# A change to a kernel

A Trainium2 kernel in Tile. Each change is traced through the code before it is run; then its result is given, and at the end why.

## The inputs

From the reference program:

~~~python
D_MODEL = 1024
BATCH = 1
SEQ = 256
DEPTH = 2
D_MIX = D_MODEL
N_ATTN_HEADS = 8
HEAD_DIM = 64
D_ATTN = N_ATTN_HEADS * HEAD_DIM
D_LRU = D_MIX - D_ATTN
N_LRU_BLOCKS = 8
LRU_BLOCK = D_LRU // N_LRU_BLOCKS
CONV_WIDTH = 4
LRU_C = 8.0
DILATED_PATTERNS = ((128, 1), (512, 4), (2048, 16))
N_BUCKETS = 32
MAX_DISTANCE = 2048
D_IN = 3 * D_ATTN + 2 * D_LRU
D_FF_DENSE = 2816
N_EXPERTS = 8
TOP_K = 2
D_FF_EXPERT = 3584
N_DENSE = (DEPTH + 1) // 2
N_MOE = DEPTH // 2
DEEPNORM_ALPHA = (2.0 * DEPTH) ** 0.25
DEEPNORM_BETA = (8.0 * DEPTH) ** -0.25
LN_EPS = 1e-5
RMS_EPS = 1e-6
NEG_INF = -1e30
kernel_name = 'hybrid_rglru_dilated_attn_moe'
f32 = jnp.float32
_drawn_inputs = setup_inputs
def setup_inputs(seed: int = 0) -> dict:
    key = jax.random.key(seed)
    ks = jax.random.split(key, 24)
    nrm = lambda k, shape, scale: jax.random.normal(k, shape, f32) * scale
    a0 = jax.random.uniform(ks[9], (DEPTH, D_LRU), f32, minval=0.9, maxval=0.999)
    s0 = a0 ** (1.0 / LRU_C)
    return {
        'x': nrm(ks[0], (BATCH, SEQ, D_MODEL), 1.0),
        'w_in': nrm(ks[1], (DEPTH, D_MODEL, D_IN), D_MODEL ** -0.5),
        'conv_w': nrm(ks[2], (DEPTH, CONV_WIDTH, 1, D_LRU), CONV_WIDTH ** -0.5),
        'conv_b': nrm(ks[3], (DEPTH, D_LRU), 0.01),
        'w_a': nrm(ks[4], (DEPTH, N_LRU_BLOCKS, LRU_BLOCK, LRU_BLOCK), LRU_BLOCK ** -0.5),
        'b_a': nrm(ks[5], (DEPTH, D_LRU), 0.01),
        'w_x': nrm(ks[6], (DEPTH, N_LRU_BLOCKS, LRU_BLOCK, LRU_BLOCK), LRU_BLOCK ** -0.5),
        'b_x': nrm(ks[7], (DEPTH, D_LRU), 0.01),
        'lru_lambda': jnp.log(s0) - jnp.log1p(-s0),
        'rel_bias': nrm(ks[8], (N_BUCKETS, N_ATTN_HEADS), 0.5),
        'g_attn': 1.0 + nrm(ks[10], (DEPTH, D_ATTN), 0.02),
        'g_lru': 1.0 + nrm(ks[11], (DEPTH, D_LRU), 0.02),
        'w_out': nrm(ks[12], (DEPTH, D_MIX, D_MODEL), D_MIX ** -0.5 * DEEPNORM_BETA),
        'ln1_g': 1.0 + nrm(ks[13], (DEPTH, D_MODEL), 0.02),
        'ln1_b': nrm(ks[14], (DEPTH, D_MODEL), 0.01),
        'ln2_g': 1.0 + nrm(ks[15], (DEPTH, D_MODEL), 0.02),
        'ln2_b': nrm(ks[16], (DEPTH, D_MODEL), 0.01),
        'ffn_w_gate': nrm(ks[17], (N_DENSE, D_MODEL, D_FF_DENSE), D_MODEL ** -0.5),
        'ffn_w_up': nrm(ks[18], (N_DENSE, D_MODEL, D_FF_DENSE), D_MODEL ** -0.5),
        'ffn_w_down': nrm(ks[19], (N_DENSE, D_FF_DENSE, D_MODEL), D_FF_DENSE ** -0.5 * DEEPNORM_BETA),
        'router_w': nrm(ks[20], (N_MOE, D_MODEL, N_EXPERTS), D_MODEL ** -0.5),
        'moe_w_gate': nrm(ks[21], (N_MOE, N_EXPERTS, D_MODEL, D_FF_EXPERT), D_MODEL ** -0.5),
        'moe_w_up': nrm(ks[22], (N_MOE, N_EXPERTS, D_MODEL, D_FF_EXPERT), D_MODEL ** -0.5),
        'moe_w_down': nrm(ks[23], (N_MOE, N_EXPERTS, D_FF_EXPERT, D_MODEL), D_FF_EXPERT ** -0.5 * DEEPNORM_BETA),
    }
def setup_inputs(seed=0):
    import zlib
    import numpy as np
    out = dict(_drawn_inputs(seed))
    spreads = {}
    factors = {'b_a': 22.949, 'b_x': 8.0, 'g_attn': 6.386, 'g_lru': 11.953}
    for name, (base, spread) in spreads.items():
        noise = np.random.default_rng([zlib.crc32(name.encode()), seed]).standard_normal(out[name].shape)
        drawn = base * np.exp(spread * noise) if base else spread * noise
        out[name] = __import__('jax').numpy.asarray(drawn.astype(out[name].dtype))
    for name, factor in factors.items():
        out[name] = (out[name] * factor).astype(out[name].dtype)
    return out
~~~

## The kernel

This version passes the check below. Parts that the changes do not touch are left out, as marked.

~~~python
import math
from contextlib import ExitStack
import concourse.bass as bass
import concourse.tile as tile
from concourse import mybir
from concourse.bass import ds
from concourse._compat import with_exitstack
F32 = mybir.dt.float32
F32R = mybir.dt.float32r
I32 = mybir.dt.int32
AF = mybir.ActivationFunctionType
ALU = mybir.AluOpType
AX = mybir.AxisListType
P = 128
D = 1024
S = 256
H = 8
DA = 512
DIN = 2560
FD = 2816
FE = 3584
E = 8
DEPTH = 2
ALPHA = (2.0 * DEPTH) ** 0.25
LN_EPS = 1e-5
RMS_EPS = 1e-6
GELU_C = math.sqrt(2.0 / math.pi)
KC = D // P
UNSEL = 1024.0
NHI = 4
SLOT = {"wb": 0, "uc": 1, "qT": 2, "kT": 3, "rg": 4, "ig": 5, "av": 6, "th": 7, "gt": 8, "tg": 9,
# ... lines 32 to 34 left out
SEQ = (None, 3, 0, 4, 1, 5, 2, 6)
CAP = (128, 64, 128, 64, 128, 64, 64, 64)
NW_BASE = 5
NW_EXTRA = 4
LOOK = 2
class WeightStream:
    def __init__(self, tc, pool, units):
        self.nc = tc.nc
        self.units = units
        self.loaded = 0
        self.n_hi = 0
        self.n_lo = 0
        self.taken = 0
        self.w = {}
        self.hl = {}
# ... lines 50 to 53 left out
        self.after = {}
        self.lent = None
    def add(self, slots):
        self.free += slots
        self._fill()
    def lend(self, slot):
        self.lent = slot
        self.add([slot])
    def shrink(self, hi, lo):
        self.add([self.ring[kind].pop(0) for kind, n in (("hi", hi), ("lo", lo)) for _ in range(n)])
    def _tile(self, slot, i, kind, dt):
        k, n = self.units[i][1]
        return slot[0].tile([P, k, n], dt, name=f"{kind}{i}", tag=slot[1])
    def _split_tile(self, i, kind):
        slot = self.ring[kind].pop(0)
        self.ring[kind].append(slot)
        return self._tile(slot, i, kind, F32R)
    def _fill(self):
        while self.free and self.loaded < len(self.units):
            self._load()
    def _load(self):
        i = self.loaded
        src, dims, scale, split = self.units[i]
        if callable(src):
# ... lines 78 to 80 left out
        self.w[i] = w
        self.loaded += 1
        if i == 0:
            for j, (a, _) in enumerate(self._parts(i)):
                self.nc.sync.dma_start(w[a], src[a])
                self.first[0](j + 1)
        elif i in (1, len(self.units) - 2, len(self.units) - 1):
            for j, (a, _) in enumerate(self._parts(i)):
                self.nc.sync.dma_start(w[a], src[a] if i == 1 else src[:, :, j])
        else:
# ... lines 91 to 93 left out
    def _parts(self, i):
        _, (k, n), scale, _ = self.units[i]
        if scale is not None:
            return [((slice(None), slice(j, j + 1)), scale[j]) for j in range(2)]
        if i < 2 or i >= len(self.units) - 2:
            m = 4 if i == 0 else 2
            return [((slice(None), slice(j * k // m, (j + 1) * k // m)), None) for j in range(m)]
        return [((slice(None),), None)]
    def _hi(self):
        i = self.n_hi
        while self.loaded <= i:
            self._load()
        w = self.w[i]
# ... lines 107 to 114 left out
        self.hl[i] = [hi]
        self.n_hi += 1
    def _lo(self, engine=None):
        i = self.n_lo
        while self.n_hi <= i:
            self._hi()
        V = engine or self.nc.vector
        w = self.w.pop(i)
        hi = self.hl[i][0]
        lo = self._split_tile(i, "lo")
        for j, (a, sc) in enumerate(self._parts(i)):
            if sc is None:
                V.tensor_tensor(out=lo[a], in0=w[a], in1=hi[a].bitcast(F32), op=ALU.subtract)
# ... lines 128 to 132 left out
        self.hl[i].append(lo)
        self.n_lo += 1
        self._freed(i)
    def _freed(self, i):
        slot = self.owner.pop(i)
        if slot == self.lent:
            self.lent = None
        else:
            self.add([slot])
    def raw(self):
        i = self.taken
        while self.loaded <= i:
            self._load()
        self.taken += 1
        self.ahead()
        return i, self.w.pop(i)
    def done(self, *ids):
        for i in ids:
            self._freed(i)
    def _is_raw(self, i):
        return not self.units[i][3]
    def ahead_hi(self, n=LOOK):
        while self.n_hi < min(len(self.units), self.taken + n):
            if self._is_raw(self.n_hi):
                self.n_hi += 1
            else:
                self._hi()
    def ahead(self, n=LOOK):
        while self.n_lo < min(len(self.units), self.taken + n):
            if self._is_raw(self.n_lo):
                self.n_lo += 1
                self.n_hi = max(self.n_hi, self.n_lo)
            else:
                self._lo()
    def next(self, look=LOOK):
        self.ahead(1)
        i = self.taken
        self.taken += 1
        self.ahead(look)
        return self.hl.pop(i)
@with_exitstack
def trunk(ctx, tc, x, xT, w_in, w_out, prm, wbd, rb, ohc, cst, ln1_g, ln1_b, ln2_g, ln2_b,
          ffn_w_gate, ffn_w_up, ffn_w_down, router_w, moe_w_gate, moe_w_up, moe_w_down, out):
    nc = tc.nc
    V, A, T, G = nc.vector, nc.scalar, nc.tensor, nc.gpsimd
    base = ctx.enter_context(tc.tile_pool(name="base", bufs=1))
    ps = ctx.enter_context(tc.tile_pool(name="ps", bufs=1, space=bass.MemoryType.PSUM))
    dram = ctx.enter_context(tc.tile_pool(name="dram", bufs=1, space=bass.MemoryType.DRAM))
    ctx.enter_context(tc.manual_schedule())
    cnt = [0]
    def sm(shape=None):
        cnt[0] += 1
        t = ps.tile([P, 512], F32, name=f"sm{cnt[0]}", tag="sm", bufs=4)
        if shape:
            t = t.rearrange("p (a b) -> p a b", a=shape)
        return t
    bank_pool = [None, None]
    def banks():
        if bank_pool[0] is not None:
            bank_pool[0].close()
        cnt[0] += 1
        bank_pool[0] = ExitStack()
        bank_pool[1] = bank_pool[0].enter_context(
            tc.tile_pool(name=f"banks{cnt[0]}", bufs=1, space=bass.MemoryType.PSUM, reuse_waits="tile"))
    def halves():
        cnt[0] += 1
        return [bank_pool[1].tile([P, 512], F32, name=f"acc{cnt[0]}_{i}", tag="acc", bufs=4) for i in range(2)]
    def big(shape=None):
        cnt[0] += 1
        t = bank_pool[1].tile([P, 1024], F32, name=f"big{cnt[0]}", tag="big", bufs=2)
        if shape:
            t = t.rearrange("p (a b) -> p a b", a=shape)
        return t
    def mm(o, l, r, first, last):
        T.matmul(o, l, r, start=first, stop=last)
    units = []
    TS = [slice(0, P), slice(P, S)]
    HS = [slice(0, 512), slice(512, 1024)]
    def prm_col(L, i, c):
        j = L * 72 + i * 4 + c
        return prms[:, j:j + 1]
    def ln_col(L, which, gb, k):
        j = L * 72 + 40 + which * 16 + gb * 8 + k
        return prms[:, j:j + 1]
    def unit(src, k, scale=None):
        units.append((src.rearrange("p (k n) -> p k n", k=k), (k, 2048 // k), scale, True))
    def mixer_units(L):
        for i in range(10):
            unit(w_in[L, i], 8 if i < 8 else 4)
        for i, c in enumerate((4, 6, 0, 2)):
            unit(w_out[L, i], 2, [prm_col(L, 8 + (c + j) // 4, (c + j) % 4) for j in range(2)])
    NB = FE // 512
    blocks = [(e, b) for e in range(E) for b in range(NB)]
    expert_id = {0: 0}
    def expert_of(s):
        if s not in expert_id:
            expert_id[s] = nc.values_load(
                idi[0:1, s - 1:s], engines=[mybir.EngineType.SP], min_val=1, max_val=E - 1,
                skip_runtime_bounds_check_because="the ranks of experts 1 to 7 are a permutation of 0 to 6")
        return expert_id[s]
    def moe_unit(w, s, b, half, k):
        def src():
            e = expert_of(s)
            if s == 0:
                return w[e, b, half].rearrange("p (k n) -> p k n", k=k)
            return w[ds(e, 1), b, half].rearrange("o p (k n) -> p (o k) n", k=k)
        units.append((src, (k, 2048 // k), None, CAP[s] == P))
    def all_units():
# ... lines 241 to 247 left out
        mixer_units(1)
        for i, (s, b) in enumerate(blocks):
            for w in (moe_w_gate, moe_w_up):
                for kh in range(2):
                    moe_unit(w, s, b, kh, 4)
            if i > 0:
                for j in range(2):
                    moe_unit(moe_w_down, *blocks[i - 1], j, 2)
        for hf in range(2):
            def src(hf=hf):
                w = moe_w_down[ds(expert_of(E - 1), 1), NB - 1]
                return w.rearrange("o u p (j d) -> p (o u) j d", j=2)[:, :, :, HS[hf]]
            units.append((src, (4, 512), None, False))
    wpool = ctx.enter_context(tc.tile_pool(name="wpool", bufs=1))
    lnp = ctx.enter_context(tc.tile_pool(name="lnp", bufs=1))
    rt = ctx.enter_context(tc.tile_pool(name="rt", bufs=1))
    mx_stack = ExitStack()
    lnq = mx_stack.enter_context(tc.tile_pool(name="lnq", bufs=1))
    mpool = mx_stack.enter_context(tc.tile_pool(name="mpool", bufs=1))
    prms = lnq.tile([P, 144], F32, name="prms")
    all_units()
    U = WeightStream(tc, wpool, units)
    mxp = ctx.enter_context(tc.tile_pool(name="mxp", bufs=1, side="right"))
    xh = mxp.tile([P, KC, S], F32R, name="xh", tag="xh")
    xl = mxp.tile([P, KC, S], F32R, name="xl", tag="xl")
    ax = mxp.tile([P, 2, D], F32, name="ax", tag="ax")
    csts = base.tile([P, 384], F32, name="csts")
# ... lines 275 to 277 left out
    setup = mpool.tile([P, 1024], F32, name="setup", tag=f"m4_{SLOT['setup']}")
# ... lines 279 to 282 left out
    trir = base.tile([P, P], F32R, name="trir")
    onesr = base.tile([P, P], F32R, name="onesr")
    ones = base.tile([P, 2], F32, name="ones")
    mhalf = base.tile([P, 1], F32, name="mhalf")
    V.memset(ones, 1.0)
    V.memset(mhalf, -0.5)
    V.tensor_scalar(onesr, ones[:, 0:1].to_broadcast([P, P]), 1.0, None, op0=ALU.mult)
    bias_t = mxp.tile([P, H, S], F32, name="bias_t", tag="bias_t")
    rw = lnq.tile([P, KC, E], F32, name="rw")
    def row_bcast(v):
        return bass.AP(tensor=v.tensor, offset=v.offset, ap=[[0, P], [1, D]])
    def ln_params(g, b, L):
        tg = lnq.tile([P, D], F32, name=f"lng{cnt[0]}", tag="lng")
        tb = lnq.tile([P, D], F32, name=f"lnb{cnt[0]}", tag="lnb")
        cnt[0] += 1
        nc.sync.dma_start(tg, row_bcast(g[L]))
        nc.sync.dma_start(tb, row_bcast(b[L]))
        return tg, tb
    def rsqrt(o, ms, eps, scale):
        V.tensor_scalar(o, ms, scale, eps, op0=ALU.mult, op1=ALU.add)
        G.tensor_tensor(out=o, in0=o, in1=mhalf, op=ALU.pow)
    class LayerNorm:
        def __init__(self, r, gb, o):
            self.r, self.gb, self.o = r, gb, o
            self.st = lnp.tile([P, 2, 6], F32, name=f"st{cnt[0]}", tag="st", bufs=2)
            self.mv = lnp.tile([P, 2], F32, name=f"mv{cnt[0]}", tag="mv", bufs=2)
            cnt[0] += 1
        def stats(self, hf):
            V.bn_stats(self.st[:, hf, :], self.r[:, HS[hf]])
        def apply(self):
            r, mv = self.r, self.mv
            V.bn_aggr(mv, self.st)
            rsqrt(mv[:, 1:2], mv[:, 1:2], LN_EPS, 1.0)
            for n in HS:
                V.scalar_tensor_tensor(r[:, n], r[:, n], mv[:, 0:1], self.gb[0][:, n],
                                       op0=ALU.subtract, op1=ALU.mult)
            for n in HS:
                V.scalar_tensor_tensor(self.o[:, n], r[:, n], mv[:, 1:2], self.gb[1][:, n],
                                       op0=ALU.mult, op1=ALU.add)
    def transpose_x(y, q, emit):
        p = sm(4)
        for j in range(4):
            k = q * 4 + j
            T.transpose(p[:, j, :], y[:, k * P:(k + 1) * P], ident)
        emit(slice(q * 4, q * 4 + 4), p)
    def run(mms, between={}):
        for i, m in enumerate(mms):
            if i in between:
                between[i]()
            mm(*m)
    xt = [rt.tile([P, D], F32, name=f"xt{t}") for t in range(2)]
    nsp8 = base.tile([P, 2, 4], F32, name="nsp8")
    for i in range(max(SLOT.values()) + 1):
        mpool.tile([P, 1024], F32, name=f"m4_{i}", tag=f"m4_{i}")
    xTs = [mpool.tile([P, 4, S], F32, name=f"xT{j}", tag=f"m4_{SLOT[f'xT{j}']}") for j in range(2)]
    ev = base.tile([P, 2, 4], F32, name="ev")
    zv = base.tile([P, 2, 4], F32, name="zv")
    z2 = base.tile([P, 2, 4], F32, name="z2")
    sr = base.tile([P, 2, 4], F32, name="sr")
    def x_part(j):
        return xTs[j // 2][:, j % 2 * 2:j % 2 * 2 + 2, :]
    def x_load(j):
        if j < 4:
            nc.sync.dma_start(x_part(j), xT[:, j * 2:j * 2 + 2, :])
    xs = [0, 0]
    def x_split(part):
        j = xs[part]
        xs[part] += 1
        if j < 4:
            a = slice(j * 2, j * 2 + 2)
            if part == 0:
                A.activation(xh[:, a, :], x_part(j), AF.Copy)
            else:
                V.tensor_tensor(out=xl[:, a, :], in0=x_part(j), in1=xh[:, a, :].bitcast(F32), op=ALU.subtract)
    warm = onesr[:, None, :].to_broadcast([P, 4, P])
    def keep_warm(n, p):
        for _ in range(n):
            mm(p[:, 0:512], onesr, warm, True, True)
    def bias_loads():
        nc.sync.dma_start(prms, prm)
        nc.sync.dma_start(rbs, rb)
        nc.sync.dma_start(ohs, ohc)
    def small_loads():
        nc.sync.dma_start(csts, cst[:, 0:384])
        nc.sync.dma_start(tri, cst[:, 384:512])
        nc.sync.dma_start(rw, router_w[0].rearrange("(k p) e -> p k e", p=P))
    U.first = (x_load, x_split)
    U.after = {2: bias_loads, 3: small_loads}
    keep_warm(9, sm())
    x_load(0)
    x_split(0)
    x_split(1)
    U.ahead()
    def softplus():
        lam = prms.rearrange("p (l n) -> p l n", l=2)[:, :, 28:32]
        G.tensor_scalar(ev, lam, -1.0, 0.0, op0=ALU.mult, op1=ALU.max)
        G.tensor_scalar(zv, lam, 1.0, 0.0, op0=ALU.mult, op1=ALU.max)
        G.tensor_tensor(out=ev, in0=ev, in1=zv, op=ALU.add)
        A.activation(ev, ev, AF.Exp, scale=-1.0)
        G.tensor_scalar(zv, ev, 2.0, None, op0=ALU.add)
        V.reciprocal(z2, zv)
# ... lines 384 to 389 left out
        G.tensor_tensor(out=sr, in0=sr, in1=zv, op=ALU.mult)
        G.tensor_scalar(ev, lam, -1.0, 0.0, op0=ALU.mult, op1=ALU.max)
        G.tensor_scalar(sr, sr, 2.0, None, op0=ALU.mult)
        G.tensor_tensor(out=sr, in0=sr, in1=ev, op=ALU.add)
        G.tensor_scalar(nsp8, sr, -8.0, None, op0=ALU.mult)
    rwg = lnq.tile([P, KC, E], F32, name="rwg")
    rwb = lnq.tile([P, E], F32, name="rwb")
    setup2 = mpool.tile([P, 1024], F32, name="setup2", tag=f"m4_{SLOT['P10']}")
    ones_f = setup2[:, 0:P]
    rwt = setup2[:, P:P + KC * E].rearrange("p (k e) -> p k e", k=KC)
    def router_setup():
        def col(gb):
            return prms[:, 112 + gb * 8:120 + gb * 8, None].to_broadcast([P, KC, E])
        G.tensor_tensor(out=rwg, in0=rw, in1=col(0), op=ALU.mult)
        G.tensor_tensor(out=rwt, in0=rw, in1=col(1), op=ALU.mult)
    def router_bias():
        V.tensor_reduce(out=rwb, in_=rwt.rearrange("p k e -> p e k"), op=ALU.add, axis=AX.X)
        p = sm()
        mm(p[:, 0:E], ones_f, rwb, True, True)
        V.tensor_copy(rwb, p[:, 0:E])
    def bias_setup():
# ... lines 411 to 414 left out
        vd = dram.tile([H, 384], F32, name="vd")
        vr = dram.tile([P, H, 384], F32, name="vr")
# ... lines 417 to 422 left out
    def proj_unit(p, w, o):
        wh, wl = w
        for c in range(2):
            cs = slice(c * P, (c + 1) * P)
            for kh in range(2):
                ks = range(kh * 4, kh * 4 + 4)
                for k in ks:
                    mm(p[:, c, o], wh[:, k, cs], xh[:, k, o], k == 0, False)
                    mm(p[:, c, o], wh[:, k, cs], xl[:, k, o], False, False)
                for k in ks:
                    mm(p[:, c, o], wl[:, k, cs], xh[:, k, o], False, k == KC - 1)
    def project():
        p = sm(2)
        proj_unit(p, U.next(), slice(0, S))
        return p
# ... lines 438 to 456 left out
    def transpose_pair(src):
        p = sm(2)
        for c in range(2):
            for t in range(2):
                T.transpose(p[:, c, TS[t]], src(t, c), ident)
        return p
    def down_mm(acc, first, last, lh, ll, wh, wl):
        for hf in range(2):
            mm(acc[hf], lh, wh[:, HS[hf]], first, False)
            mm(acc[hf], lh, wl[:, HS[hf]], False, False)
        for hf in range(2):
            mm(acc[hf], ll, wh[:, HS[hf]], False, last)
    def mixer(L, pool, prev):
        def mt(shape, name, dt=F32):
            if name in SLOT:
                return pool.tile(shape, dt, name=f"{name}_{L}", tag=f"m4_{SLOT[name]}")
            m2 = math.prod(shape[1:]) == 512
            if m2:
                return pool.tile(shape, dt, name=f"{name}_{L}", tag="m2", bufs=NM2)
            return lnp.tile(shape, dt, name=f"{name}_{L}", tag=name)
# ... lines 477 to 481 left out
        def conv(j, p):
            for c in range(2):
                cc = 2 * j + c
                A.activation(uc[:, cc, :], p(c), AF.Identity, scale=prm_col(L, 3, cc), bias=prm_col(L, 4, cc))
            for c in range(2):
                cc = 2 * j + c
                for w, sh in ((2, 1), (1, 2), (0, 3)):
                    V.scalar_tensor_tensor(uc[:, cc, sh:], p(c)[:, :S - sh], prm_col(L, w, cc), uc[:, cc, sh:],
                                           op0=ALU.mult, op1=ALU.add)
        def project_to(dst, j, scale):
            p = project()
            A.activation(dst[:, 2 * j:2 * j + 2, :], p, AF.Copy, scale=scale)
# ... lines 494 to 539 left out
        V.tensor_tensor(out=rg, in0=av, in1=av, op=ALU.mult)
        V.scalar_tensor_tensor(th, rg, 1.0, th, op0=ALU.add, op1=ALU.mult)
        V.tensor_tensor(out=ig, in0=ig, in1=uc, op=ALU.mult)
        project_to(kT, 1, 1.0)
        A.activation(th, th, AF.Sqrt, scale=-0.25)
        V.tensor_tensor(out=ig, in0=ig, in1=th, op=ALU.mult)
# ... lines 546 to 549 left out
        def project_gate(j):
            p = project()
            o = slice(2 * j, 2 * j + 2)
            A.activation(gt[:, o, :], p, AF.Copy)
            A.activation(tg[:, o, :], p, AF.Square)
# ... lines 555 to 558 left out
        Z = mt([P, 2, H], "Z")
# ... lines 560 to 569 left out
        def exps(par):
            for t, Pt in enumerate((P0[par], P1[par])):
                for c in range(4):
                    h = 2 * c + par
                    A.activation(Pt[:, c, :], Pt[:, c, :], AF.Exp, bias=mx[:, t, par, c:c + 1],
                                 accum_out=Z[:, t, h:h + 1])
# ... lines 576 to 590 left out
        V.tensor_scalar(tg, tg, 0.044715, 1.0, op0=ALU.mult, op1=ALU.add)
        V.tensor_tensor(out=tg, in0=tg, in1=gt, op=ALU.mult)
        A.activation(tg, tg, AF.Tanh, scale=GELU_C)
        V.scalar_tensor_tensor(gt, tg, 1.0, gt, op0=ALU.add, op1=ALU.mult)
        V.tensor_tensor(out=gt, in0=gt, in1=uc, op=ALU.mult)
# ... lines 596 to 615 left out
        V.tensor_tensor(out=Ll, in0=gt, in1=Lh.bitcast(F32), op=ALU.subtract)
# ... lines 617 to 633 left out
        def out_l(u, mid=None):
            wh, wl = U.next(2)
            for t in range(2):
                if t and mid:
                    mid()
                if u == 0:
                    pl[t] = big(2)
                p = pl[t]
                for j in range(2):
                    c = 2 * u + j
                    down_mm((p[:, 0, :], p[:, 1, :]), c == 0, c == 3, Lh[:, c, TS[t]], Ll[:, c, TS[t]],
                            wh[:, j, :], wl[:, j, :])
        def out_r(t):
            V.scalar_tensor_tensor(r[t], pl[t].rearrange("p a b -> p (a b)"), rl[:, t:t + 1], r[t],
                                   op0=ALU.mult, op1=ALU.add)
# ... lines 649 to 660 left out
        O = mt([P, 2, H, 64], "O")
# ... lines 662 to 677 left out
        def o_transposes(t):
            q = sm(4)
            for c in range(4):
                T.transpose(q[:, c, :], Of[t][:, c * P:(c + 1) * P], ident)
            oT.append(q)
# ... lines 683 to 693 left out
        def mms(t, hf):
            p = pas[t][hf] = sm()
            n = HS[hf]
            m = []
            for c in range(4):
                wh, wl = wA[c // 2]
                m.append((p, Ah[:, c, TS[t]], wh[:, c % 2, n], c == 0, False))
                m.append((p, Ah[:, c, TS[t]], wl[:, c % 2, n], False, False))
            for c in range(4):
                m.append((p, Al[:, c, TS[t]], wA[c // 2][0][:, c % 2, n], False, c == 3))
            return m
        def add(t, hf, aside=False):
            n = HS[hf]
            if aside:
                q = mt([P, 512], "aside")
                A.activation(q, pas[t][hf], AF.Copy, scale=ra[:, t:t + 1])
                G.tensor_tensor(out=r[t][:, n], in0=r[t][:, n], in1=q, op=ALU.add)
            else:
                V.scalar_tensor_tensor(r[t][:, n], pas[t][hf], ra[:, t:t + 1], r[t][:, n], op0=ALU.mult, op1=ALU.add)
        return mms, add, gb
    def dense(pool, prev):
        nfp = FD // 256
        n_split = [0]
        def split(src):
            hhl = pool.tile([P, 2, 2, S], F32R, name=f"hhl{cnt[0]}", tag=f"m4_{4 + n_split[0] % 4}")
            cnt[0] += 1
            n_split[0] += 1
            A.activation(hhl[:, 0], src, AF.Copy)
            V.tensor_tensor(out=hhl[:, 1], in0=src, in1=hhl[:, 0].bitcast(F32), op=ALU.subtract)
            return hhl
        def glu(pg, pu):
            sg = pool.tile([P, 2, S], F32, name=f"sg{cnt[0]}", tag="m2", bufs=NM2)
            A.activation(sg, pg, AF.Silu)
            V.tensor_tensor(out=sg, in0=sg, in1=pu, op=ALU.mult)
            return split(sg)
        def down(fp, t, w, hhl):
            for j in range(2):
                down_mm(acc[t], fp == 0 and j == 0, fp == nfp - 1 and j == 1,
                        hhl[:, 0, j, TS[t]], hhl[:, 1, j, TS[t]], w[0][:, j, :], w[1][:, j, :])
        px = first_projects(prev)
# ... lines 734 to 736 left out
        sg = pool.tile([P, 2, S], F32, name="sgx", tag="m2", bufs=NM2)
        for t in range(2):
            A.activation(sg[:, t, :], px[t][:, 0, :], AF.Silu)
            V.tensor_tensor(out=sg[:, t, :], in0=sg[:, t, :], in1=px[t][:, 1, :], op=ALU.mult)
        for fp in range(1, nfp):
# ... lines 742 to 745 left out
            if fp == nfp - 1:
                U.ahead(3)
            hcur = glu(pg, pu)
            if fp < nfp - 1:
                w = U.next()
                for t in range(2):
                    down(fp - 1, t, w, hprev)
            hprev, hold = hcur, hprev
        U._lo(G)
        w = [U.next(1), U.next(0)]
        hh = [hold, hprev]
        def part(t, hf, i):
            n = HS[hf]
            h, (wh, wl) = hh[i], w[i]
            m = []
            for c in range(2):
                m.append((acc[t][hf], h[:, 0, c, TS[t]], wh[:, c, n], False, False))
                m.append((acc[t][hf], h[:, 0, c, TS[t]], wl[:, c, n], False, False))
            for c in range(2):
                m.append((acc[t][hf], h[:, 1, c, TS[t]], wh[:, c, n], False, i == 1 and c == 1))
            return m
        def mms(t, hf):
            if t == 0:
                return (part(0, 0, 0) + part(0, 1, 0) if hf == 0 else []) + part(0, hf, 1)
            return part(t, hf, 0) + part(t, hf, 1)
        def add(t, hf, aside=False):
            n = HS[hf]
            if aside:
                q = pool.tile([P, 512], F32, name="aside", tag="m2", bufs=NM2)
                A.activation(q, acc[t][hf], AF.Copy)
                G.tensor_tensor(out=ax[:, t, n], in0=ax[:, t, n], in1=q, op=ALU.add)
            else:
                V.tensor_tensor(out=ax[:, t, n], in0=ax[:, t, n], in1=acc[t][hf], op=ALU.add)
# ... lines 779 to 781 left out
    def x_emit(t, later=None):
        def emit(a, p):
            h = xh[:, a, TS[t]]
            A.activation(h, p, AF.Copy)
            def low():
                V.tensor_tensor(out=xl[:, a, TS[t]], in0=p, in1=h.bitcast(F32), op=ALU.subtract)
            if later is None:
                low()
            else:
                later.append(low)
        return emit
    def scaled(t):
        G.tensor_scalar(ax[:, t, :], xt[t], ALPHA, None, op0=ALU.mult)
    def boundary(f):
# ... lines 796 to 802 left out
        run(mms(1, 0))
        add(1, 0, True)
        ln[1].stats(0)
        later = []
# ... lines 807 to 814 left out
        def rest():
            U.ahead(2)
            scaled(1)
        return [lambda: transpose_x(xt[1], 0, x_emit(1)), lambda: transpose_x(xt[1], 1, x_emit(1)), rest]
# ... lines 819 to 821 left out
    xf = [mpool.tile([P, 4, S], F32, name=f"xf{q}", tag=f"m4_{SLOT[f'xf{q}']}") for q in range(2)]
    def xf_emit(t):
        def emit(a, p):
            A.activation(xf[a.start // 4][:, :, TS[t]], p, AF.Copy)
        return emit
    mms, add, gb = f
    ln = [LayerNorm(ax[:, t, :], gb, xt[t]) for t in range(2)]
    def center(t):
        mv = ln[t].mv
        V.bn_aggr(mv, ln[t].st)
        V.tensor_scalar(ax[:, t, HS[0]], ax[:, t, HS[0]], mv[:, 0:1], None, op0=ALU.subtract)
        rsqrt(mv[:, 1:2], mv[:, 1:2], LN_EPS, 1.0)
        V.tensor_scalar(ax[:, t, HS[1]], ax[:, t, HS[1]], mv[:, 0:1], None, op0=ALU.subtract)
    def normalise(t):
        for n in HS:
            V.scalar_tensor_tensor(xt[t][:, n], ax[:, t, n], ln[t].mv[:, 1:2], gb[0][:, n],
                                   op0=ALU.mult, op1=ALU.mult)
            G.tensor_tensor(out=xt[t][:, n], in0=xt[t][:, n], in1=gb[1][:, n], op=ALU.add)
    lg = rt.tile([P, 2, E], F32, name="lg")
    cmp = lnq.tile([P, 2, E, 2, E], F32, name="cmp")
    rank = rt.tile([P, 2, E], F32, name="rank")
    sel = rt.tile([P, 2, E], F32R, name="sel")
    def logits(t):
        p = sm()
        for k in range(KC):
            mm(p[:, 0:E], xf[k // 4][:, k % 4, TS[t]], rwg[:, k, :], k == 0, k == KC - 1)
        return p
    def select(t, p):
        V.scalar_tensor_tensor(lg[:, t, :], p[:, 0:E], ln[t].mv[:, 1:2], rwb, op0=ALU.mult, op1=ALU.add)
        le = lg[:, t, :, None].to_broadcast([P, E, E])
        lj = lg[:, t, None, :].to_broadcast([P, E, E])
        c = cmp[:, t]
        V.tensor_tensor(out=c[:, :, 0, :], in0=lj, in1=le, op=ALU.is_equal)
        V.tensor_tensor(out=c[:, :, 0, :], in0=c[:, :, 0, :], in1=jmask[:, t], op=ALU.mult)
        V.tensor_tensor(out=c[:, :, 1, :], in0=lj, in1=le, op=ALU.is_gt)
        V.tensor_reduce(out=rank[:, t, :], in_=c.rearrange("p e a j -> p e (a j)"), op=ALU.add, axis=AX.X)
        V.tensor_scalar(sel[:, t, :], rank[:, t, :], 1.5, None, op0=ALU.is_lt)
    for hf in range(2):
        run(mms(0, hf))
# ... lines 861 to 885 left out
    ep = moe_stack.enter_context(tc.tile_pool(name="ep", bufs=1, reuse_waits="tile"))
    U.add([(ring_stack.enter_context(tc.tile_pool(name=f"wx{j}", bufs=1, side="right", reuse_waits="tile")), "w")
           for j in range(NW_EXTRA)])
    U.lend((mxp, "ax"))
    pr = rt.tile([P, 2, E], F32, name="pr")
    pos = rt.tile([P, 2, E], F32, name="pos")
    mxl = rt.tile([P, 2], F32, name="mxl")
    zs = rt.tile([P, 2], F32, name="zs")
    nmean = rt.tile([P, 2], F32, name="nmean")
    cntf = rt.tile([P, 1], F32, name="cntf")
    cnti = rt.tile([1, 1], I32, name="cnti")
    cnt8 = ep.tile([P, E], F32, name="cnt8")
    cap8 = ep.tile([P, E], F32, name="cap8")
    rank7 = ep.tile([P, E - 1], F32, name="rank7")
    cmp7 = ep.tile([P, E - 1, 2, E - 1], F32, name="cmp7")
    perm = ep.tile([P, E - 1, E - 1], F32, name="perm")
    tmp7 = ep.tile([P, E - 1, E - 1], F32, name="tmp7")
    id7 = ep.tile([P, E - 1], F32, name="id7")
    posq = ep.tile([P, 2, E], F32, name="posq")
    prq = ep.tile([P, 2, E], F32, name="prq")
    idi = ep.tile([1, E - 1], I32, name="idi")
    pp = sm()
    mm(pp[:, 0:2 * E], trir, sel.rearrange("p t e -> p (t e)"), True, False)
    mm(pp[:, E:2 * E], onesr, sel[:, 0, :], False, True)
    keep_warm(3, halves()[0])
    V.tensor_copy(pos, pp[:, 0:2 * E].rearrange("p (t e) -> p t e", t=2))
    selv = sel.bitcast(F32)
    def one_hot(pool, posc, name, T=P, bufs=1):
        oh = pool.tile([P, 2, P // T, T], F32, name=name, tag="oh", bufs=bufs)
        for t in range(2):
            V.tensor_scalar(oh[:, t], iota[:, None, 0:T].to_broadcast([P, P // T, T]), posc(t), None,
                            op0=ALU.is_equal)
        return oh
    def gather(oh, dst, T=P):
        n = 512 // T
        for q in range(KC // n):
            p = sm()[:, 0:n * T].rearrange("p (a b) -> p a b", a=n)
            for j in range(n):
                k = q * n + j
                for t in range(2):
                    mm(p[:, j, :], xt[t][:, k * P:(k + 1) * P], oh[:, t, 0, :], t == 0, t == 1)
            dst(slice(q * n, q * n + n), p)
    def transposed_one_hot(pool, oh, name):
        p = sm()
        for t in range(2):
            T.transpose(p[:, t * P:(t + 1) * P], oh[:, t].rearrange("p c n -> p (c n)"), ident)
        oht = pool.tile([P, 2, P], F32R, name=name, tag="oht")
        V.tensor_copy(oht, p[:, 0:2 * P].rearrange("p (t n) -> p t n", t=2))
        return oht
    def y_split(pool, a, name, tags=("y0", "y1")):
        if tags is None:
            y = pool.tile([P, 2, 512], F32R, name=name, tag="g", bufs=3)
            y = [y[:, i, :] for i in range(2)]
        else:
            y = [pool.tile([P, 512], F32R, name=f"{name}{i}", tag=tags[i]) for i in range(2)]
        A.activation(y[0], a, AF.Copy)
        V.tensor_tensor(out=y[1], in0=a, in1=y[0].bitcast(F32), op=ALU.subtract)
        return y
    def combine(oht, y, hf, prc):
        for t in range(2):
            p = sm()
            mm(p, oht[:, t, :], y[0], True, False)
            mm(p, oht[:, t, :], y[1], False, True)
            V.scalar_tensor_tensor(ax[:, t, HS[hf]], p, prc(t), ax[:, t, HS[hf]], op0=ALU.mult, op1=ALU.add)
    st = {}
    ohe = {}
    def expert_one_hot(s):
        ohe[s] = one_hot(ep, lambda t: (pos if s == 0 else posq)[:, t, s:s + 1], f"oh{s}", CAP[s], 2)
    def start_expert(s):
        wide = CAP[s] == P
        g = [ep.tile([P, KC, CAP[s]], F32R if wide else F32, name=f"g{s}_{i}", tag="g", bufs=3)
             for i in range(1 + wide)]
        def dst(a, p):
            A.activation(g[0][:, a, :], p, AF.Copy)
            if wide:
                V.tensor_tensor(out=g[1][:, a, :], in0=p, in1=g[0][:, a, :].bitcast(F32), op=ALU.subtract)
        gather(ohe[s], dst, CAP[s])
        st[s] = g
    def moe_project(s, g, between=None):
        T_ = CAP[s]
        C = P // T_
        n = 512 // C
        p = sm()[:, 0:n]
        for kh in range(2):
            if C == 1:
                wh, wl = U.next()
            else:
                i, w = U.raw()
            if kh == 1 and between is not None:
                between()
            for k in range(4):
                kk = kh * 4 + k
                if C == 1:
                    mm(p, g[0][:, kk, :], wh[:, k, :], kk == 0, False)
                    mm(p, g[0][:, kk, :], wl[:, k, :], False, False)
                    mm(p, g[1][:, kk, :], wh[:, k, :], False, kk == KC - 1)
                    continue
                for c in range(C):
                    mm(p[c * T_:(c + 1) * T_, :], g[0][:, kk, :], w[:, k, c * n:(c + 1) * n], kk == 0, kk == KC - 1)
            if C > 1:
                U.done(i)
        return p
    acc = {}
    def transpose_block(s, b, h):
        nj = 4 * CAP[s] // P
        wide = CAP[s] == P
        p = sm(4)
        for j in range(nj):
            T.transpose(p[:, j, :], h[:, j * P:(j + 1) * P], ident)
        ht = [ep.tile([P, nj, P], F32R if wide else F32, name=f"ht{s}_{b}_{i}", tag=f"ht{i}") for i in range(1 + wide)]
        A.activation(ht[0], p[:, 0:nj, :], AF.Copy)
        if wide:
            V.tensor_tensor(out=ht[1], in0=p, in1=ht[0].bitcast(F32), op=ALU.subtract)
        return ht
    def down_block(s, b, ht):
        if b == 0:
            acc[s] = halves()
        a = acc[s]
        T_ = CAP[s]
        C = P // T_
        if C == 1:
            for u in range(2):
                wh, wl = U.next()
                for j in range(2):
                    c = u * 2 + j
                    first, last = b == 0 and c == 0, b == NB - 1 and c == 3
                    for hf in range(2):
                        mm(a[hf], ht[0][:, c, :], wh[:, j, HS[hf]], first, False)
                        mm(a[hf], ht[0][:, c, :], wl[:, j, HS[hf]], False, False)
                    for hf in range(2):
                        mm(a[hf], ht[1][:, c, :], wh[:, j, HS[hf]], False, last)
            return
        (i0, w0), (i1, w1) = U.raw(), U.raw()
        for j in range(2):
            for hf in range(2):
                for c, w in enumerate((w0, w1)):
                    r = slice(c * T_, (c + 1) * T_)
                    mm(a[hf][r], ht[0][:, j, r], w[:, j, HS[hf]], b == 0 and j == 0, b == NB - 1 and j == 1)
        U.done(i0, i1)
    def finish_expert(s):
        oht = transposed_one_hot(ep, ohe[s], f"oht{s}")
        for hf in range(2):
            y = y_split(ep, acc[s][hf], f"y{s}_{hf}_")
            yield
            combine(oht, y, hf, lambda t: prq[:, t, s:s + 1])
    expert_one_hot(0)
    U.ahead(3)
    V.tensor_reduce(out=mxl, in_=lg, op=ALU.max, axis=AX.X, negate=True)
    for t in range(2):
        A.activation(pr[:, t, :], lg[:, t, :], AF.Exp, bias=mxl[:, t:t + 1])
    A.activation(zs, mxl, AF.Silu)
    start_expert(0)
    def route_weights():
        pc = sm()
        for t in range(2):
            mm(pc[:, 0:E], onesr, sel[:, t, :], t == 0, t == 1)
        V.tensor_copy(cnt8, pc[:, 0:E])
        n = E - 1
        le = cnt8[:, 1:E, None].to_broadcast([P, n, n])
        lj = cnt8[:, None, 1:E].to_broadcast([P, n, n])
        V.tensor_tensor(out=cmp7[:, :, 0, :], in0=lj, in1=le, op=ALU.is_equal)
        V.tensor_tensor(out=cmp7[:, :, 0, :], in0=cmp7[:, :, 0, :], in1=jmask[:, 0, 1:E, 1:E], op=ALU.mult)
        V.tensor_tensor(out=cmp7[:, :, 1, :], in0=lj, in1=le, op=ALU.is_gt)
        V.tensor_reduce(out=rank7, in_=cmp7.rearrange("p e a j -> p e (a j)"), op=ALU.add, axis=AX.X)
        for s in range(1, E):
            V.tensor_scalar(perm[:, s - 1, :], rank7, float(SEQ[s]), None, op0=ALU.is_equal)
        V.tensor_scalar(id7, iota[:, 1:E], UNSEL, None, op0=ALU.add)
        V.tensor_tensor(out=tmp7, in0=perm, in1=id7[:, None, :].to_broadcast([P, n, n]), op=ALU.mult)
        V.tensor_reduce(out=id7, in_=tmp7, op=ALU.add, axis=AX.X)
        V.tensor_copy(idi, id7[0:1, :])
        V.tensor_tensor(out=pr, in0=pr, in1=selv, op=ALU.mult)
        V.tensor_reduce(out=zs, in_=pr, op=ALU.add, axis=AX.X)
        V.reciprocal(zs, zs)
        V.tensor_tensor(out=pr, in0=pr, in1=zs[:, :, None].to_broadcast([P, 2, E]), op=ALU.mult)
        for src, dst in ((pos, posq), (pr, prq)):
            V.tensor_copy(dst[:, :, 0:1], src[:, :, 0:1])
            for t in range(2):
                V.tensor_tensor(out=tmp7, in0=perm, in1=src[:, t, None, 1:E].to_broadcast([P, n, n]), op=ALU.mult)
                V.tensor_reduce(out=dst[:, t, 1:E], in_=tmp7, op=ALU.add, axis=AX.X)
        V.memset(cap8[:, 0:1], float(CAP[0]))
        V.tensor_scalar(cap8[:, 1:E], perm[:, 0, :], float(CAP[1]), None, op0=ALU.mult)
        for s in range(2, E):
            V.scalar_tensor_tensor(cap8[:, 1:E], perm[:, s - 1, :], float(CAP[s]), cap8[:, 1:E],
                                   op0=ALU.mult, op1=ALU.add)
        V.tensor_tensor(out=cnt8, in0=cnt8, in1=cap8, op=ALU.subtract)
        V.tensor_reduce(out=cntf, in_=cnt8, op=ALU.max, axis=AX.X)
        V.tensor_scalar(cnti, cntf[0:1, 0:1], 0.0, None, op0=ALU.max)
    pend = None
    for s, b in blocks:
        g = st[s]
        hts = []
        pg = moe_project(s, g, None if pend is None else lambda: hts.append(transpose_block(*pend)))
        n = 512 * CAP[s] // P
        h = ep.tile([P, n], F32, name=f"h{s}_{b}", tag="h")
        A.activation(h, pg, AF.Silu)
        if (s, b) == (0, 0):
            route_weights()
        if s == 1 and b == 0:
            assert U.lent is None
            ax = mxp.tile([P, 2, D], F32, name="axm", tag="ax")
            for t in range(2):
                scaled(t)
        if b == 1 and s > 0:
            next(fin)
        pu = moe_project(s, g)
        V.tensor_tensor(out=h, in0=h, in1=pu, op=ALU.mult)
        if b == NB - 1 and s + 1 < E:
            start_expert(s + 1)
        if pend is not None:
            down_block(*pend[0:2], hts[0])
            if b == 1 and s > 0:
                next(fin, None)
            if b == 0:
                fin = finish_expert(s - 1)
                next(fin)
        if b == 2 and s + 1 < E:
            expert_one_hot(s + 1)
        if (s, b) == (E - 1, 3):
            oht_last = transposed_one_hot(ep, ohe[E - 1], f"oht{E - 1}")
        pend = (s, b, h)
    gbt = wpool.tile([P, 2, D], F32, name="gb2", tag=next(tag for pool, tag in U.free if pool is wpool))
    nc.sync.dma_start(gbt[:, 0, :], row_bcast(ln2_g[1]))
    nc.sync.dma_start(gbt[:, 1, :], row_bcast(ln2_b[1]))
    ht = transpose_block(*pend)[0]
    def last_down(hf, w, js):
        for j in js:
            for c in range(2):
                r = slice(c * 64, c * 64 + 64)
                mm(acc[E - 1][hf][r], ht[:, j, r], w[:, 2 * j + c, :], False, j == 1)
    def last_split(hf):
        return y_split(ep, acc[E - 1][hf], f"y{E - 1}_{hf}_", (("y0", "y1"), None)[hf])
    def last_combine(hf, y):
        combine(oht_last, y, hf, lambda t: prq[:, t, E - 1:E])
# ... lines 1119 to 1126 left out
    with tc.If(mc > 0):
        V.tensor_tensor(out=pos, in0=pos, in1=cap8[:, None, :].to_broadcast([P, 2, E]), op=ALU.subtract)
        with tc.For_i(0, E, 1) as e:
            oacc = halves()
            for rnd in range(2):
                with tc.tile_pool(name=f"ov{rnd}", bufs=1) as ov, tc.tile_pool(name=f"ow{rnd}", bufs=2) as ow:
                    pc = ov.tile([P, 2], F32, name=f"pc{rnd}")
                    wc = ov.tile([P, 2], F32, name=f"wc{rnd}")
                    for src, dst in ((pos, pc), (pr, wc)):
                        V.tensor_copy(dst[:, :, None], src[:, :, ds(e, 1)])
                    if rnd:
                        V.tensor_scalar(pc, pc, -float(P), None, op0=ALU.add)
                    oh = one_hot(ov, lambda t: pc[:, t:t + 1], f"oho{rnd}")
                    gx = ov.tile([P, KC, P], F32, name=f"gx{rnd}")
                    def dst(a, p):
                        A.activation(gx[:, a, :], p, AF.Copy)
                    gather(oh, dst)
                    for b in range(NB):
                        pgu = []
                        for w in (moe_w_gate, moe_w_up):
                            p = sm()
                            for kh in range(2):
                                wt = ow.tile([P, 4, 512], F32, name=f"wo{cnt[0]}", tag="wo")
# ... lines 1150 to 1154 left out
                        h = ov.tile([P, 512], F32, name=f"ho{rnd}_{b}", tag="ho")
                        A.activation(h, pgu[0], AF.Silu)
                        V.tensor_tensor(out=h, in0=h, in1=pgu[1], op=ALU.mult)
                        p = sm(4)
                        for j in range(4):
                            T.transpose(p[:, j, :], h[:, j * P:(j + 1) * P], ident)
                        hT = ov.tile([P, 4, P], F32, name=f"hT{rnd}_{b}", tag="hT")
                        A.activation(hT, p, AF.Copy)
                        for u in range(2):
                            wt = ow.tile([P, 2, D], F32, name=f"wd{rnd}_{b}_{u}", tag="wo")
                            nc.sync.dma_start(wt, moe_w_down[ds(e, 1), b, u].rearrange("o p (k d) -> p (o k) d", k=2))
                            for j in range(2):
                                c = u * 2 + j
                                for hf in range(2):
                                    mm(oacc[hf], hT[:, c, :], wt[:, j, hf * 512:(hf + 1) * 512],
                                       b == 0 and c == 0, b == NB - 1 and c == 3)
                    oht = transposed_one_hot(ov, oh, f"ohto{rnd}")
                    for hf in range(2):
# ... lines 1173 to 1178 left out
    for t in range(2):
# ... lines 1180 to 1184 left out
        for n in HS:
            A.activation(xt[t][:, n], ax[:, t, n], AF.Identity, bias=nmean[:, t:t + 1])
    for t in range(2):
        for n in HS:
# ... lines 1189 to 1194 left out
_NAMES = ["x", "xT", "w_in", "w_out", "prm", "wbd", "rb", "ohc", "cst", "ln1_g", "ln1_b", "ln2_g", "ln2_b",
          "ffn_w_gate", "ffn_w_up", "ffn_w_down", "router_w", "moe_w_gate", "moe_w_up", "moe_w_down"]
def _layout(i):
# ... lines 1198 to 1203 left out
    def cblk(w, c0, n):
        k = w.shape[0] // P
        return w[:, c0:c0 + n].reshape(k, P, n).transpose(1, 0, 2).reshape(P, k * n)
    def rblk(w, r0, n):
        return w[r0:r0 + n * P].reshape(n, P, -1).transpose(1, 0, 2).reshape(P, -1)
# ... lines 1209 to 1223 left out
    def cols(v):
        return v.reshape(-1, 4, P).transpose(2, 0, 1).reshape(P, -1)
    prm = []
    for L in range(DEPTH):
# ... lines 1228 to 1230 left out
        prm += [a[n][L].reshape(KC, P).T for n in ("ln1_g", "ln1_b", "ln2_g", "ln2_b")]
    r["prm"] = np.ascontiguousarray(np.concatenate(prm, axis=1))
    wbd = np.zeros((DEPTH, P, 2, 4, P), f)
    for g, n in enumerate(("w_a", "w_x")):
        for c in range(4):
            for s in range(2):
# ... lines 1237 to 1257 left out
    cst[:, 256:384] = np.tile((np.arange(8)[None] < np.arange(8)[:, None]).reshape(1, 64), 2)
    r["cst"] = cst
    return r
def kernel(**inputs):
# ... lines 1262 to 1265 left out
    data = _layout({k: np.asarray(v) for k, v in inputs.items()})
    arrays, args = {}, []
    for name in _NAMES:
        v = data[name]
        arrays[f"in_{name}_dram"] = v
        args.append(nc.dram_tensor(f"in_{name}_dram", v.shape, mybir.dt.from_np(v.dtype), kind="ExternalInput").ap())
    args.append(nc.dram_tensor("out_0_dram", (S, D), F32, kind="ExternalOutput").ap())
# ... lines 1273 to 1277 left out
~~~

## The check

Each version is built for the chip and then run in the instruction-level simulator with its race detector on. The run must end, and the outputs must be finite and agree with the reference within bounds. A version can fail by a data race, a semaphore race, a deadlock, NaN or inf, wrong values, a read of memory that it has not written, or a refusal by the build. The simulator fills memory that was never written with NaN and refuses most reads of bytes that still belong to an earlier tile. Tile gives a tile its slot at its first write; tiles of one tag take their slots in the order in which the code first writes them, while other ready work may be reordered; a deadlock over slots is found when the kernel is built.

## Change 1, to the kernel above

~~~diff
--- before.py
+++ after.py
@@ -222,7 +222,9 @@
         for i, c in enumerate((4, 6, 0, 2)):
             unit(w_out[L, i], 2, [prm_col(L, 8 + (c + j) // 4, (c + j) % 4) for j in range(2)])
     NB = FE // 512
-    blocks = [(e, b) for e in range(E) for b in range(NB)]
+    blocks = [(0, 0), (0, 1), (0, 2), (1, 0), (1, 1)]
+    blocks += [x for b in range(3, NB) for x in ((0, b), (1, b - 1))] + [(1, NB - 1)]
+    blocks += [(s, b) for s in range(2, E) for b in range(NB)]
     expert_id = {0: 0}
     def expert_of(s):
         if s not in expert_id:
@@ -907,6 +909,9 @@
     pp = sm()
     mm(pp[:, 0:2 * E], trir, sel.rearrange("p t e -> p (t e)"), True, False)
     mm(pp[:, E:2 * E], onesr, sel[:, 0, :], False, True)
+    pc = sm()
+    for t in range(2):
+        mm(pc[:, 0:E], onesr, sel[:, t, :], t == 0, t == 1)
     keep_warm(3, halves()[0])
     V.tensor_copy(pos, pp[:, 0:2 * E].rearrange("p (t e) -> p t e", t=2))
     selv = sel.bitcast(F32)
@@ -1028,17 +1033,7 @@
             y = y_split(ep, acc[s][hf], f"y{s}_{hf}_")
             yield
             combine(oht, y, hf, lambda t: prq[:, t, s:s + 1])
-    expert_one_hot(0)
-    U.ahead(3)
-    V.tensor_reduce(out=mxl, in_=lg, op=ALU.max, axis=AX.X, negate=True)
-    for t in range(2):
-        A.activation(pr[:, t, :], lg[:, t, :], AF.Exp, bias=mxl[:, t:t + 1])
-    A.activation(zs, mxl, AF.Silu)
-    start_expert(0)
-    def route_weights():
-        pc = sm()
-        for t in range(2):
-            mm(pc[:, 0:E], onesr, sel[:, t, :], t == 0, t == 1)
+    def route_ranks():
         V.tensor_copy(cnt8, pc[:, 0:E])
         n = E - 1
         le = cnt8[:, 1:E, None].to_broadcast([P, n, n])
@@ -1053,6 +1048,16 @@
         V.tensor_tensor(out=tmp7, in0=perm, in1=id7[:, None, :].to_broadcast([P, n, n]), op=ALU.mult)
         V.tensor_reduce(out=id7, in_=tmp7, op=ALU.add, axis=AX.X)
         V.tensor_copy(idi, id7[0:1, :])
+    expert_one_hot(0)
+    V.tensor_reduce(out=mxl, in_=lg, op=ALU.max, axis=AX.X, negate=True)
+    route_ranks()
+    U.ahead(3)
+    for t in range(2):
+        A.activation(pr[:, t, :], lg[:, t, :], AF.Exp, bias=mxl[:, t:t + 1])
+    A.activation(zs, mxl, AF.Silu)
+    start_expert(0)
+    def route_experts():
+        n = E - 1
         V.tensor_tensor(out=pr, in0=pr, in1=selv, op=ALU.mult)
         V.tensor_reduce(out=zs, in_=pr, op=ALU.add, axis=AX.X)
         V.reciprocal(zs, zs)
@@ -1071,35 +1076,35 @@
         V.tensor_reduce(out=cntf, in_=cnt8, op=ALU.max, axis=AX.X)
         V.tensor_scalar(cnti, cntf[0:1, 0:1], 0.0, None, op0=ALU.max)
     pend = None
-    for s, b in blocks:
+    fin = iter(())
+    hot = {(0, 1): 1, (1, NB - 2): 2, **{(s, 2): s + 1 for s in range(2, E - 1)}}
+    for i, (s, b) in enumerate(blocks):
         g = st[s]
         hts = []
         pg = moe_project(s, g, None if pend is None else lambda: hts.append(transpose_block(*pend)))
         n = 512 * CAP[s] // P
         h = ep.tile([P, n], F32, name=f"h{s}_{b}", tag="h")
         A.activation(h, pg, AF.Silu)
-        if (s, b) == (0, 0):
-            route_weights()
-        if s == 1 and b == 0:
+        if i == 0:
+            route_experts()
+        if (s, b) == (1, 0):
             assert U.lent is None
             ax = mxp.tile([P, 2, D], F32, name="axm", tag="ax")
             for t in range(2):
                 scaled(t)
-        if b == 1 and s > 0:
-            next(fin)
+        next(fin, None)
         pu = moe_project(s, g)
         V.tensor_tensor(out=h, in0=h, in1=pu, op=ALU.mult)
-        if b == NB - 1 and s + 1 < E:
-            start_expert(s + 1)
+        if i + 1 < len(blocks) and blocks[i + 1][1] == 0:
+            start_expert(blocks[i + 1][0])
         if pend is not None:
             down_block(*pend[0:2], hts[0])
-            if b == 1 and s > 0:
-                next(fin, None)
-            if b == 0:
-                fin = finish_expert(s - 1)
+            next(fin, None)
+            if pend[1] == NB - 1:
+                fin = finish_expert(pend[0])
                 next(fin)
-        if b == 2 and s + 1 < E:
-            expert_one_hot(s + 1)
+        if (s, b) in hot:
+            expert_one_hot(hot[s, b])
         if (s, b) == (E - 1, 3):
             oht_last = transposed_one_hot(ep, ohe[E - 1], f"oht{E - 1}")
         pend = (s, b, h)
~~~

### Trace

1. The hunks, in order.
   - `blocks`: the order of expert and block pairs, which also orders `units` in `all_units`.
   - `pc = sm()` with two matmuls moves ahead of `keep_warm` (tag "sm", 4 banks; `sel`, `onesr`).
   - `route_weights` is cut into `route_ranks` (cnt8, cmp7, rank7, perm, id7, tmp7, idi) and `route_experts` (pr, zs, posq, prq, cap8, cnt8, cntf, cnti). `route_ranks` runs before `U.ahead(3)`, `route_experts` in the first block.
   - Main loop: `fin = iter(())`, `hot`, the test for `start_expert`, the test for `finish_expert`, the place of the `axm` allocation. Tags "g" (3), "oh" (2), "oht", "y0", "y1", "h", "ht0", "ht1", "acc" (4 banks) and the lent slot are touched.

2. The list by hand, with NB = 3584 // 512 = 7: (0,0) (0,1) (0,2) (1,0) (1,1) (0,3) (1,2) (0,4) (1,3) (0,5) (1,4) (0,6) (1,5) (1,6) (2,0) and so on to (7,6). Each of 56 pairs appears once: expert 0 has b = 0..2 and 3..6, expert 1 has 0, 1, 2..5 and 6. Each expert still meets b = 0 first and b = 6 last, which the start and stop flags in `down_block` need.

3. Do the units match their consumption? `all_units` emits, per block, two gate units, two up units, then for i > 0 two down units of `blocks[i - 1]`. The loop calls `moe_project` twice and then `down_block(*pend[0:2], ...)`, with `pend` the previous entry of the same list. The split flag is `CAP[s] == P` for that unit's own s, and `U.next()` or `U.raw()` is chosen by the same CAP. At (1,0) the sequence is four raw units followed by two split ones for the down of (0,2), and both sides agree.

4. Mixed raw and split units in the stream. In `ahead`, a raw unit gives `self.n_lo += 1` and `self.n_hi = max(self.n_hi, self.n_lo)`, so `_lo` never meets a raw unit at `n_hi`. `next` runs `self.ahead(1)` and then `ahead(look)`: at most the unit in use and two more are split, the same maximum as a run of consecutive split units. `raw` holds at most two slots in `down_block`, given back by `U.done(i0, i1)`. No larger ring demand arises from mixing.

5. When is the first dynamic id read? `expert_of(1)` reads `idi[0:1, 0:1]`, and the first expert-1 unit is now MoE unit 4 + 6 + 6 = 16, against 4·7 + 2·6 = 40 before. If a load reached unit 16 before `idi` was written, the read would fail. The `idi` write is `V.tensor_copy(idi, id7[0:1, :])` in `route_ranks`, before `U.ahead(3)`. Earlier loads come from `U.add` and `U.lend`: five base slots, four extra and one lent hold ten raw tiles, and units already split give back a slot each. With a lookahead of two or three splits that reaches about 13 loaded units. The calls in the omitted lines, and any slots from `shrink`, are unseen. The printed count stays below 17, so no failure follows from it, but this margin is thinner than before. Every load after `route_ranks` has `idi` written earlier in program order.

6. Does `assert U.lent is None` still hold at (1,0), now loop index 3? At the assert, `taken` has advanced by 4 + 6 + 6 + 2 = 18 MoE units. The lent slot is filled at once by `_fill` in `lend`, with a unit below 16 by step 5. Units 0 to 15 are expert 0's split units, whose `_lo` ends with `self._freed(i)`, which sets `self.lent = None`. All were split before being taken, so the assert holds. `axm` is then first written by `scaled(t)`, after all reads of the lent tile have been emitted. The first reader of the new `ax` is `combine` at (1,6), later.

7. `pc` in PSUM. Allocations on "sm" are `pp`, then `pc`; both are read (`V.tensor_copy(pos, ...)`, `V.tensor_copy(cnt8, pc[:, 0:E])`) before any further `sm()` call, because `keep_warm` uses `halves()` and `expert_one_hot(0)` takes no PSUM. The two matmuls have flags True/False and False/True in `pc`'s own bank. Per the Trainium skill's PSUM page, the first flag clears bits over its own bank and quadrants only, so `pp` is not disturbed. The later `pc = ov.tile(...)` rebinds the closure name, but `route_ranks` was called long before.

8. The split routing function. `route_ranks` reads `cnt8`, `jmask`, `iota`, all written by then; it writes `perm` and `idi`. `route_experts` redefines `n = E - 1` and uses `pr`, `selv`, `zs`, `pos`, `perm`, `tmp7`, `cnt8`, none of which is a local of the other half. `pr` gets its Exp before `start_expert(0)`. `zs` gets Silu of `mxl` and is then overwritten by the reduction, ordered by Tile as before. `tmp7` reuse stays on the Vector engine after `id7` is reduced. DVE operands are SBUF except `pc`, a legal single PSUM input.

9. Tag "g", three slots. Expert 0 takes two (CAP 128, wide), expert 1 takes one (CAP 64). `start_expert(1)` fires at (0,2), since `blocks[3][1] == 0`. All three are live until (0,6), and no fourth is written before (1,6). At (1,6) the next block is (2,0), and `start_expert(2)` comes after both projections of (1,6), expert 1's last reads; expert 0's last reads were at (0,6). The slots are reusable without a cycle.

10. Tag "oh", two slots. `oh1` is made at (0,1), after `posq` is written in iteration 0, and read at (0,2). `oh2` is made at (1,5), taking `oh0`'s slot. Is `oh0` still to be read? At (1,5) `pend` is (0,6), so `pend[1] == NB - 1` creates `finish_expert(0)` and `next(fin)` emits `transposed_one_hot(ep, ohe[0], ...)` before the `hot` line. That is the last read of `oh0`. `oh3` at (2,2) follows `finish_expert(1)` at (2,0). Keys (2,2) to (6,2) supply experts 3 to 7, each before its start at b = 6.

11. The generator, three resumptions. For expert 0: created and stepped at (1,5) (oht, y of hf 0); first `next(fin, None)` in (1,6) does combine hf 0 and y of hf 1; the second does combine hf 1 and ends. At (2,0) the exhausted generator returns None, and `fin` is replaced by `finish_expert(1)` after `down_block`. For s ≥ 2 the steps fall at b = 0 and b = 1, as before. "oht", "y0" and "y1" never overlap two live owners; `oht_last` at (7,3) follows expert 6's finish at (7,1).

12. Accumulators. The `keep_warm` bank is one; only the written half claims a slot. acc[0] takes two more at index 1 and acc[1] two at index 4, the fourth bank and the released warm one. Four banks hold both open experts, each expert in its own banks, so no start flag of one clears the other's bits. acc[2] is written at (2,1), after acc[0]'s last y at (1,6). Its four "acc" banks plus four "sm" banks make eight, unchanged.

13. "h", "ht0", "ht1" and "sm" in the loop. The transposes of `pend` are emitted inside the gate projection, before the new `h` is written, and `ht` is consumed in the same iteration. Shapes now alternate (512 and 256 columns) from (1,1) to (1,5), on tags already sized to the larger. `pg` is read by Silu after at most one more `sm()`, and `pu` at once, so four banks suffice.

14. Weighing. No slot cycle, unwritten read or wrong pairing was found. The riskiest new access is the read of `idi` for unit 16; it closes on `V.tensor_copy(idi, id7[0:1, :])` emitted before `U.ahead(3)`, with the prefetch depth before it partly in unseen lines. The "oh" reuse closes on the `finish_expert` call preceding the `hot` line, the "acc" reuse on that generator's next step in (1,6). The forecast is that the version will pass.

Verdict before the run: it passes the check (chance of passing: 86 in 100).

### Result

The version passed the check. It also gave the right result on a Trainium2 chip.

## Why change 1 passed

A near version read memory that it had not written, or went out of bounds:

~~~text
RuntimeError: Attempt to read data for sbuf tensor idi_3903 (id: 359) accessed memory that's potentially conflicting with
  - lng92_3056 (line 297, id: 263)
~~~

From that version to this one:

~~~diff
--- before.py
+++ after.py
@@ -1051,6 +1051,4 @@
     expert_one_hot(0)
     V.tensor_reduce(out=mxl, in_=lg, op=ALU.max, axis=AX.X, negate=True)
-    U.ahead(2)
-    print("STATE", U.loaded, U.n_hi, U.n_lo, U.taken)
     route_ranks()
     U.ahead(3)
~~~

The new `blocks` list brings expert 1 forward. Its first weight unit is MoE unit 4 + 6 + 6 = 16, where the old order put it at 40. Loading that unit calls `expert_of(1)`, whose `nc.values_load` reads `idi[0:1, 0:1]`. The weight stream loads well ahead of use, so a prefetch call near `route_ranks` is the fragile place.

`V.tensor_copy(idi, id7[0:1, :])` now stands in `route_ranks`, and `route_ranks()` is called before `U.ahead(3)`. Every load from that point on follows the write in program order.

The near version called `U.ahead(2)` (with a print) before `route_ranks()`. The splits in that call, two at most, freed enough slots for `_fill` to reach unit 16, so `idi` was read unwritten. The message names `idi` and `lng92`; likely `ep` reuses the memory of `lnq`, whose release is in left-out lines. The deciding rule comes from the check and the message: most reads of bytes still belonging to an earlier tile are refused, and this one was. In the kernel before the change, `U.ahead(3)` also came before the `idi` write. There the distance to unit 40 protected it, as the first dynamic read came later.

The other reuses close on the printed order: `finish_expert(0)` reads `ohe[0]` before `expert_one_hot(2)`, and `acc` holds four banks for two open experts.

The trace in hindsight. The forecast was right. Step 5 decided it, through the order of `route_ranks` and `U.ahead(3)`; step 14 repeats that. One estimate in step 5 is false: "reaches about 13 loaded units" for a lookahead of two or three splits. "The printed count stays below 17" holds for the printed slots alone and did not bound the real depth. The near run reached unit 16, hence at least 17 loaded MoE units, within `U.ahead(2)`; the slots the count lacked are in lines left out, `shrink` likely among them. The prefetch estimate was a guess, and step 6 leans on it for the lent slot. The passing run settles that no load before `route_ranks()` reached unit 16, and that `assert U.lent is None` held.

To carry over. When a reordering brings forward the first weight unit whose address comes from a computed index, place the write of that index before any prefetch call that could reach the unit, and do not rely on an estimated prefetch depth.
